# A change to a kernel

A Trainium2 kernel in raw Bass. Each change is traced through the code before it is run; then its result is given, and at the end why.

## The inputs

From the reference program:

~~~python
D_MODEL = 2048
BATCH = 1
SEQ = 256
DEPTH = 1
PLE_DIM = 256
D_MIX = D_MODEL
MLSTM_HEADS = 4
MLSTM_HEAD_DIM = (D_MIX // 2) // MLSTM_HEADS
MLSTM_WIDTH = MLSTM_HEADS * MLSTM_HEAD_DIM
MLSTM_CHUNK = 64
FOX_HEADS = 8
FOX_HEAD_DIM = (D_MIX - MLSTM_WIDTH) // FOX_HEADS
FOX_WIDTH = FOX_HEADS * FOX_HEAD_DIM
FOX_BLOCK = 128
D_FF = ((8 * D_MODEL // 3 + 255) // 256) * 256
CONV_WIDTH = 3
EPS = 1e-6
IN_SIZES = (MLSTM_WIDTH, MLSTM_WIDTH, MLSTM_WIDTH, MLSTM_WIDTH, MLSTM_HEADS, MLSTM_HEADS,
            FOX_WIDTH, FOX_WIDTH, FOX_WIDTH, FOX_HEADS)
IN_TOTAL = sum(IN_SIZES)
D_MIX_2 = D_MODEL
CONV_W = D_MIX_2 // 2
CONV_GROUPS = 16
GLA_HEADS = 4
GLA_DV = D_MIX_2 - CONV_W
HEAD_V = GLA_DV // GLA_HEADS
GLA_DK = GLA_DV // 2
HEAD_K = GLA_DK // GLA_HEADS
GATE_RANK = 16
GATE_TAU = 16
CHUNK = 64
CONV_K = 3
D_FF_2 = 5632
D_IN = 3 * CONV_W + 2 * GLA_DK + 2 * GLA_DV + GATE_RANK
_drawn_inputs = setup_inputs
def setup_inputs(seed=0):
    out = dict(first_inputs(seed))
    for name, value in second_inputs(seed + 1).items():
        if name != "x":
            out[name + "_2"] = value
    return out
def setup_inputs(seed=0):
    import zlib
    import numpy as np
    out = dict(_drawn_inputs(seed))
    spreads = {}
    factors = {'mlstm_out_g': 7.127,
     'fox_q_g': 8.0,
     'fox_k_g': 8.0,
     'ffn_norm_g': 3.949,
     'conv_b': 5.588,
     'ple_norm_g': 200.0,
     'b_mod_2': 4.752,
     'mix_pre_w_2': 12.787,
     'mix_post_w_2': 42.672,
     'gate_w2_2': 3.214,
     'gate_b_2': 200.0,
     'gla_norm_w_2': 200.0,
     'ffn_pre_w_2': 19.517,
     'ffn_post_w_2': 43.632}
    for name, (base, spread) in spreads.items():
        noise = np.random.default_rng([zlib.crc32(name.encode()), seed]).standard_normal(out[name].shape)
        drawn = base * np.exp(spread * noise) if base else spread * noise
        out[name] = __import__('jax').numpy.asarray(drawn.astype(out[name].dtype))
    for name, factor in factors.items():
        out[name] = (out[name] * factor).astype(out[name].dtype)
    return out
~~~

## The kernel

This version passes the check below. Parts that the changes do not touch are left out, as marked.

~~~python
from concourse import bass, mybir
F32 = mybir.dt.float32
F32R = mybir.dt.float32r
I32 = mybir.dt.int32
ALU = mybir.AluOpType
ACT = mybir.ActivationFunctionType
AX_X = mybir.AxisListType.X
P = 128
T = 256
D = 2048
KC = D // P
EPS = 1e-6
STRIP = 512
NB = STRIP // P
GK = 2
# ... lines 16 to 24 left out
MOD_HALVES = D // MOD_IN
# ... lines 26 to 28 left out
NORM_CHUNKS = (2, 2, 4, 4, 4)
# ... lines 30 to 43 left out
class Layer:
# ... lines 45 to 51 left out
        self.g0, self.n0, self.h0 = Layer.count_g, Layer.count_n, Layer.count_h
# ... lines 53 to 73 left out
    def mod_tiles(self, i, s, j):
        if self.mod is None:
            return ()
        if not self.unrolled:
            half = self.per_pair // 2
# ... lines 79 to 92 left out
    def end(self):
# ... lines 94 to 113 left out
class Steps:
    def __init__(self, eng, sem):
        self.eng, self.sem, self.n, self.i, self.per = eng, sem, 0, None, 0
    def mark(self, ins):
        ins.then_inc(self.sem, 1)
        self.n += 1
    def wait(self):
        self.eng.wait_ge(self.sem, self.n if self.i is None else self.i * self.per + (self.n - self.first * self.per))
    def do(self, ins):
        self.mark(ins)
        self.wait()
# ... lines 125 to 133 left out
def for_pairs(eng, layer, body, steps=None, per=0, peel=False):
# ... lines 135 to 146 left out
def two_block_kernel(nc, a, out):
    layers = plan_layers()
# ... lines 149 to 188 left out
    def sb(name, shape, dt=F32, over=None, skip=0):
        size = 4
        for n in shape[1:]:
            size *= n
        if over is None:
            offset = at[0]
            at[0] += -(-size // 32) * 32
        else:
            offset = place[over] + skip
        place[name] = offset
        return nc.alloc_sbuf_tensor_at(name, shape, dt, offset=offset)
# ... lines 200 to 204 left out
    xr = sb("xr", [P, 2, D])
# ... lines 206 to 216 left out
    c_row = sb("c_row", [P, D])
    conv_tmp = sb("conv_tmp", [P, NB, T], over="mod_w")
    ident = sb("ident", [P, P])
    ones = sb("ones", [P, P])
    causal = sb("causal", [P, P])
    causalT = sb("causalT", [P, P])
    up1_rstd = sb("up1_rstd", [P, T], over="causal")
    half = sb("half", [P, NB, T])
    act_out = sb("act_out", [P, NB, T])
# ... lines 226 to 232 stand in the diff
        return mix[:, :, :].rearrange("p b t -> p (b t)")[:, blk * T:blk * T + n]
    xn = mixcols(40, 2 * D).rearrange("p (t d) -> p t d", t=2)
    norm_diag = mixcols(40, T).rearrange("p (t n) -> p t n", t=2)
    shifted = mix[:, 0:16, :]
    sig = mixcols(16, 2 * D).rearrange("p (t d) -> p t d", t=2)
    z1 = mixcols(16, 2 * D).rearrange("p (t d) -> p t d", t=2)
    proj_made = mixcols(16, 2 * D).rearrange("p (t d) -> p t d", t=2)
    proj_back = mixcols(0, 2 * D).rearrange("p (t d) -> p t d", t=2)
    x_cols, p_cols = mix[:, 32:48, :], mix[:, 48:50, :]
    in1_diag = mixcols(56, T).rearrange("p (t n) -> p t n", t=2)
# ... lines 243 to 249 stand in the diff
        return stat[:, m, 0:8].rearrange("p (t k) -> p t k", k=4)[:, :, k0:k1]
    def mean_part(m):
        return stat[:, m, 8:10]
    def deviation(m, t=None):
        return stat[:, m, 10:12] if t is None else stat[:, m, 10 + t:11 + t]
    def rstd_of(m, t=None):
        return stat[:, m, 12:14] if t is None else stat[:, m, 12 + t:13 + t]
    def strip_cols(k):
        return slice(k * STRIP, (k + 1) * STRIP)
    OUTER = [(t, slice(h * (D // 2), (h + 1) * (D // 2))) for t in range(2) for h in range(2)]
# ... lines 260 to 275 left out
    evac_done = sem("evac_done")
    mod_full = [sem(f"mod_full{i}") for i in range(MOD_RING)]
    mod_used = sem("mod_used")
    names = """gain_loaded par_loaded c_loaded gate_loaded gate2_loaded p_loaded gw2_loaded consts
        proj_stored proj_loaded gated cleared pad2_zeroed masks_made
        cact_made row_sq y_sq var_made std_made hn_hi x_ready
        diag_made rstd_spread rstd_copied norm_diag_made xn_turned row_half gate_rstd gate_vec_made gate_vec_stored gain_row_loaded gain_row_0_loaded
        gate_hi gate_lo gate_ps gate_half gate_sum gate_ln gates_ready y_hi
        m_scores m_arg m_masked m_exp m_weighed m_num m_floor m_h m_sq m_ss m_var m_std m_og m_y
        f_sq f_var f_std f_scaled f_cols f_queries f_normed cols_turned cols_made
# ... lines 286 to 292 stand in the diff
    FOX_SQUARES = {(0, 3): ((0, 0, 0), (0, 0, 1)), (0, 4): ((0, 1, 0), (0, 1, 1)),
                   (2, 7): ((1, 0, 0),), (3, 0): ((1, 0, 1),), (3, 1): ((1, 1, 0),), (3, 4): ((1, 1, 1),)}
    FOX_NORM = {1: 0, 4: 1}
    FOX_PAIR = {2: 0, 3: 1, 5: 2, 6: 3}
# ... lines 297 to 329 left out
    g_sq, g_sd, g_one = mix[:, 76:78, :], mix[:, 78, :], mix[:, 84, :]
    g_cum = mix[:, 72:76, :]
    g_log = mix[:, 76:80, :]
    g_qk = mix[:, 60:68, :]
# ... lines 334 to 345 left out
    shift_m, scale_m, gate_m, shift_f, scale_f, gate_f = (modT[:, k * KC:(k + 1) * KC] for k in range(6))
# ... lines 347 to 349 left out
    with block as block:
        @block.sync
        def _(sp):
# ... lines 353 to 358 left out
            def stream(name):
                layer = layers[name]
                def pair(i):
                    for s in range(2):
                        for j in range(layer.G):
                            slot = layer.slot_int(i, s, j) if layer.unrolled else layer.slot(s, j)
                            sp.wait_ge(lo_made, layer.group(i, s, j) + 1)
                            sp.dma_start(w_raw[:, slot, :, :], source[name](i, s, j)).then_inc(w_full[slot], 16)
                            if name == "proj1" and (i, s) != (0, 0):
                                for k in {1: (0,), 2: (1,), 3: (2, 3)}[2 * i + s]:
                                    load_x(k)
                            if name == "in1a" and s == 0 and 1 <= j < 5:
                                load_rows(j - 1)
                for_pairs(sp, layer, pair)
# ... lines 373 to 380 left out
        def _(pool):
# ... lines 382 to 404 left out
            pool.dma_start(c_row[:, :], a["c_2"].broadcast_to([P, D])).then_inc(S["c_loaded"], 16)
            pool.wait_ge(evac_done, 2 + layers["proj1"].end)
            for k in range(4):
                pool.wait_ge(w_used, in1 + g16 + 1 + k)
                pool.dma_start(proj_rows[:, :, strip_cols(k)], proj_made[:, :, strip_cols(k)]).then_inc(S["proj_stored"], 16)
# ... lines 410 to 416 left out
            pool.wait_ge(evac_done, 2 + layers["down1"].end)
            pool.dma_start(g_raw2, a["gates_2"]).then_inc(S["gate2_loaded"], 16)
            pool.dma_start(gate_w2, a["gate_w2_2"][0]).then_inc(S["gw2_loaded"], 16)
            pool.wait_ge(evac_done, 2 + layers["in2"].n0 + 1)
# ... lines 421 to 433 left out
            pool.wait_ge(evac_done, 2 + layers["up2"].end)
# ... lines 435 to 437 left out
        def _(act):
            steps = Steps(act, S["act_step"])
            tally = Tally()
            def wait(name, by=1):
                act.wait_ge(S[name], tally.next(name, by))
# ... lines 443 to 453 left out
            def copy_half(layer, i, s):
# ... lines 455 to 458 left out
                nc.scalar.activation(half[:, :, :], PS[:, st:st + NB, T:2 * T], ACT.Copy).then_inc(half_made, 1)
            def stream(name, piece=None, side=None, evac=None, opening=None):
                layer = layers[name]
                def pair(i, first=False):
                    for s in range(2):
                        for j in range(layer.G):
                            if layer.lead > 1 and layer.last_strip(i, s):
                                if j == layer.G - layer.lead:
                                    evac(layer, i, s, 0)
                                if j == layer.G - 1:
                                    evac(layer, i, s, 1)
                            elif j == layer.G - 1:
                                if not layer.in_rows(i, s):
                                    copy_half(layer, i, s)
                                elif evac:
                                    evac(layer, i, s, None)
                            if not (layer.late and layer.from_end(i, s, j) == 1):
                                split_hi(layer, i, s, j)
                            if opening and s == 0 and (first or layer.unrolled and i == 0):
                                opening(j)
                            if piece and (s or not first):
                                piece(layer, i if s else i - 1, 1 - s, j)
                            if side:
                                side(2 * i + s, j)
                for_pairs(act, layer, pair, peel=piece is not None)
            def all_out(name):
                act.wait_ge(evac_done, 2 + layers[name].end)
            def row_squares(m, k, out=square_out):
                for t in range(2):
                    ins = nc.scalar.activation(out[:, t, :], xr[:, t, strip_cols(k)], ACT.Square, accum_out=part(m, t, k))
                ins.then_inc(S["row_sq"], 1)
            def half_squares(m, t, k, src, made, out=square_out):
                nc.scalar.activation(out[:, t, :], src, ACT.Square, accum_out=part(m, t, k)).then_inc(S[made], 1)
            def post_squares(m, half):
                def evac(layer, i, s, half_strip):
                    k = 2 * i + s
                    bank = 4 * ((layer.n0 + s) % 2)
                    for t in range(2) if half_strip is None else (half_strip,):
                        if half_strip == 0:
                            act.wait_ge(S["row_half"], half)
                        else:
                            act.wait_ge(w_used, layer.group(i, s, layer.G - 1) + 1 + RING)
                        half_squares(m, t, k, PS[:, bank + t, :], "y_sq")
# ... lines 502 to 511 stand in the diff
            def preload(func):
                steps.wait()
                steps.mark(nc.scalar.activation(table_of[:, :], ones[:, 0:1], func))
            def squares_beside(name, m):
                def side(n, j):
                    if n and j == 2:
                        act.wait_ge(evac_done, layers[name].n0 + n + 2)
                        row_squares(m, n - 1)
                return side
            def std(m, t=None):
                wait("var_made")
                nc.scalar.activation(deviation(m, t), deviation(m, t), ACT.Sqrt).then_inc(S["std_made"], 1)
# ... lines 524 to 535 left out
            def norm_start(name, gain, shift, after):
                norm_hi(name, gain, shift, 0)
                norm_hi(name, gain, shift, 1)
                late_hi(after)
                norm_hi(name, gain, shift, 2)
                def opening(j):
                    if j < 2:
                        norm_hi(name, gain, shift, 3 + j)
                return opening
# ... lines 545 to 578 left out
            def in1_norm(n, j):
                if (n, j) in ((0, 4), (0, 5)):
# ... lines 581 to 585 left out
                    ins.then_inc(S["row_sq"], 1)
# ... lines 587 to 622 left out
            def mixers1(n, j):
# ... lines 624 to 651 left out
                if n in MLSTM:
# ... lines 653 to 665 left out
                    if j == 6:
                        wait("m_h")
                        nc.scalar.activation(m_sq, mix[:, 2 * h:2 * h + 2, :], ACT.Square).then_inc(S["m_sq"], 1)
                for f, e, t in FOX_SQUARES.get((n, j), ()):
                    act.wait_ge(evac_done, 2 + layers["in1b"].n0 + 3 * f + e - 1)
                    for b in range(NB):
                        c = 2 * NB * t + NB * e + b
                        ins = nc.scalar.activation(fox_sq[:, c * P:(c + 1) * P], fox_rows(e, f, t, b), ACT.Square,
                                                   accum_out=fox_ss[:, c:c + 1])
# ... lines 675 to 683 left out
                if n == 11 and j == 5:
                    act.wait_ge(evac_done, layers["in1b"].n0 + n + 2)
# ... lines 686 to 714 left out
            def hidden(func, at, base):
                def piece(layer, i, s, j):
# ... lines 717 to 719 left out
                    if s == 1 and j == at:
                        act.wait_ge(S["h2_made"], i + (base + 1))
                        nc.scalar.activation(hs[:, bass.ds(i * NB, NB), 0:T], half[:, :, :], ACT.Copy).then_inc(S["h2_hi"], 1)
                return piece
            def down_side(up, piece):
                def side(n, j):
# ... lines 726 to 780 left out
            def load_gain(name, n, k):
                act.wait_ge(S["gate_vec_stored"], 16 * (k + 1))
                act.wait_ge(evac_done, 2 + layers[name].n0 + n)
                act.dma_start(gain_row, gate_rows[k:k + 1, strip_cols(n)].broadcast_to([P, STRIP])).then_inc(S["gain_row_loaded"], 16)
# ... lines 785 to 789 left out
            def mixers2(n, j):
# ... lines 791 to 793 left out
                if (n, j) == (1, 4):
                    wait("g_pre", GH)
# ... lines 796 to 798 left out
                if (n, j) == (1, 6):
                    nc.scalar.activation(g_log, g_log, ACT.Ln, bias=1.0).then_inc(S["g_ln"], 1)
                if n in GLA_DECAY and j == gla_first(n) + 2:
                    wait("g_arg")
                    nc.scalar.activation(g_qk, g_qk, ACT.Exp, scale=1.0 / GATE_TAU).then_inc(S["g_decay"], 1)
                if n in GLA_NORM and j == 3:
                    wait("g_var")
                    nc.scalar.activation(g_sd, g_sd, ACT.Sqrt).then_inc(S["g_std"], 1)
                if n in GLA_HEAD and j == 5:
                    h = GLA_HEAD[n]
                    wait("g_out")
                    nc.scalar.activation(g_sq.rearrange("p b t -> p (b t)"), PS[:, ps + 1, :], ACT.Square).then_inc(S["g_sq"], 1)
                    nc.scalar.activation(mixcols(48 + 2 * h, 2 * T), PS[:, ps + 1, :], ACT.Copy).then_inc(S["g_o"], 1)
                if n == 11 and j in (1, 2):
                    wait("c_y")
                    split_upper(0, NB * (j - 1), cf[j - 1])
                if (n, j) == (11, 3):
                    act.wait_ge(evac_done, layers["in2"].n0 + n + 2)
                    nc.scalar.activation(mix[:, 40:44, :], mix[:, 40:44, :], ACT.Silu).then_inc(S["r_silu"], 1)
# ... lines 818 to 821 left out
            wait("g_y")
            split_upper(8, 48)
            all_out("in2")
            nc.scalar.activation(mix[:, 44:48, :], mix[:, 44:48, :], ACT.Silu).then_inc(S["r_silu"], 1)
            wait("g_y")
            split_upper(12, 52)
            def out2_side(n, j):
                if j == 2:
# ... lines 830 to 840 stand in the diff
            stream("up2", piece=up2_piece, opening=up2_opening)
            down2_side = down_side("up2", up2_piece)
            def down2_beside(n, j):
                down2_side(n, j)
# ... lines 845 to 848 left out
                if (n, j) == (1, layers["down2"].G - 7):
                    act.dma_start(gain_row_0, gate_rows[1:2, strip_cols(0)].broadcast_to([P, STRIP])).then_inc(S["gain_row_0_loaded"], 16)
# ... lines 851 to 854 left out
        def _(dve):
            steps = Steps(dve, S["dve_step"])
            tally = Tally()
            V = nc.vector
            def wait(name, by=1):
                dve.wait_ge(S[name], tally.next(name, by))
            def mod_tile(layer, i, m):
# ... lines 862 to 864 left out
                V.scalar_tensor_tensor(w, w, 1.0, c, ALU.mult, ALU.mult,
                                       accum_out=mod_part[:, m % MOD_HALVES, bass.ds(block, 1)]).then_inc(mod_used, 1)
# ... lines 867 to 880 left out
            def stream(name, evac, per=0, piece=None, side=None, opening=None, early=None):
                layer = layers[name]
                def pair(i, first=False):
                    for s in range(2):
                        for j in range(layer.G):
                            ps = PS[:, 4 * ((layer.n0 + s) % 2):4 * ((layer.n0 + s) % 2) + NB, :]
                            if layer.lead > 1 and layer.last_strip(i, s):
                                if j == layer.G - layer.lead:
                                    evac(layer, i, s, ps, 0)
                                if j == layer.G - 1:
                                    evac(layer, i, s, ps, 1)
                            elif j == layer.G - 1 and evac:
                                if not layer.in_rows(i, s):
                                    dve.wait_ge(half_made, layer.halved(i, s))
                                evac(layer, i, s, ps, None)
                            if not (layer.late and layer.from_end(i, s, j) <= 2):
                                split_lo(layer, i, s, j)
                            if opening and s == 0 and (first or layer.unrolled and i == 0):
                                opening(j)
                            if early:
                                early(2 * i + s, j)
                            for m in layer.mod_tiles(i, s, j):
                                mod_tile(layer, i, m)
                            if piece and (s or not first):
                                piece(layer, i if s else i - 1, 1 - s, j)
                            if side:
                                side(2 * i + s, j)
                for_pairs(dve, layer, pair, steps, per, peel=piece is not None)
# ... lines 909 to 916 left out
            def to_listed(strips, rstd=None):
                def evac(layer, i, s, ps, _):
# ... lines 919 to 928 left out
                    elif rstd is None:
                        V.tensor_tensor(mix[:, blk:blk + NB, :], ps[:, :, 0:T], half[:, :, :], ALU.add).then_inc(evac_done, 1)
# ... lines 931 to 935 left out
            def to_rows(layer, i, s, ps, _):
                x = xr[:, :, strip_cols(2 * i + s)]
                strip_used(layer, i, s)
                V.tensor_tensor(x, x, ps[:, 0:2, :], ALU.add).then_inc(evac_done, 1)
            def early_mean(m):
                steps.do(V.tensor_reduce(mean_part(m), parts(m, 0, 3), AX_X, ALU.add))
                steps.do(V.tensor_scalar(mean_part(m), mean_part(m), 1.0 / D, EPS, ALU.mult, ALU.add))
            def last_mean(m, t=None):
                if t is None:
                    last, mean = parts(m, 3, 4)[:, :, 0], mean_part(m)
                else:
                    last, mean = part(m, t, 3), stat[:, m, 8 + t:9 + t]
                V.scalar_tensor_tensor(deviation(m, t), last, 1.0 / D, mean, ALU.mult, ALU.add).then_inc(S["var_made"], 1)
            def whole_mean(m, n):
                steps.do(V.tensor_reduce(mean_part(m), parts(m, 0, n), AX_X, ALU.add))
                V.tensor_scalar(deviation(m), mean_part(m), 1.0 / D, EPS, ALU.mult, ALU.add).then_inc(S["var_made"], 1)
# ... lines 952 to 958 stand in the diff
                    ins.then_inc(S["norm_diag_made"], 1)
                def lo(q):
                    c0, n = sum(NORM_CHUNKS[:q]), NORM_CHUNKS[q]
                    turned = norm_turned(name, q)
                    wait("hn_hi")
                    if q >= NORM_WHOLE:
                        V.tensor_tensor(xs[:, c0:c0 + n, T:2 * T], shifted[:, c0:c0 + n, :], xs[:, c0:c0 + n, 0:T].bitcast(F32),
                                        ALU.subtract).then_inc(S["x_ready"], 1)
                        return
                    for b in range(n):
                        ins = V.tensor_scalar(shifted[:, c0 + b, :], xs[:, c0 + b, 0:T].bitcast(F32), shift[:, c0 + b:c0 + b + 1], None,
                                              ALU.subtract)
                    steps.do(ins)
                    for b in range(n):
                        c = c0 + b
                        ins = V.scalar_tensor_tensor(xs[:, c, T:2 * T], turned[:, b, :], gain[:, c:c + 1], shifted[:, c, :],
                                                     ALU.mult, ALU.subtract)
# ... lines 976 to 984 stand in the diff
                    if j < 2:
                        lo(3 + j)
                return opening
            def scaled_lo(src, gain, k, at=int):
                wait("hn_hi")
                for b in range(NB):
                    c = NB * k + b
                    ins = V.scalar_tensor_tensor(xs[:, at(c), T:2 * T], src[:, b, :], par[:, PCOL[gain] + c:PCOL[gain] + c + 1],
# ... lines 993 to 1022 left out
            def to_store(layer, i, s, ps, _):
                k = 2 * i + s
                strip_used(layer, i, s)
                V.tensor_copy(proj_made[:, :, strip_cols(k)], PS[:, 2 * k:2 * k + 2, :]).then_inc(evac_done, 1)
# ... lines 1027 to 1030 left out
            def in1_norm(n, j):
                if (n, j) == (0, 0):
                    x_lo(3)
                if (n, j) == (0, 5):
                    wait("row_sq", 2)
# ... lines 1036 to 1044 left out
                if (n, j) == (1, 3):
# ... lines 1046 to 1051 left out
                    V.tensor_scalar(g, g, par[0:GATES, N_PAR:N_PAR + 1], None, ALU.add).then_inc(S["gate_sum"], 1)
# ... lines 1053 to 1091 left out
            def mlstm_var(ps):
                wait("m_ss")
                V.tensor_scalar(m_sd, PS[:, ps + 3, 0:T], 1.0 / MD, EPS, ALU.mult, ALU.add).then_inc(S["m_var"], 1)
# ... lines 1095 to 1105 left out
            def mixers1(n, j):
                ps = spare("in1b", n)
                if n in FOX_SUMS and j == 5:
                    wait("f_sq", 4)
                    V.tensor_scalar(fox_rstd, fox_ss, 1.0 / FD, EPS, ALU.mult, ALU.add).then_inc(S["f_var"], 1)
# ... lines 1111 to 1138 left out
                if n in MLSTM:
                    h = MLSTM[n]
                    if j == 1:
# ... lines 1142 to 1144 left out
                        V.scalar_tensor_tensor(m_w[:, 2 * P:3 * P], neg_M[:, P:2 * P], u_col(1, h), causalT[:, :],
                                               ALU.add, ALU.add).then_inc(S["m_masked"], 1)
# ... lines 1147 to 1235 left out
            def down_side(up, piece):
                def side(n, j):
# ... lines 1238 to 1268 left out
            def gate1_side(n, j):
                if (n, j) == (0, 1):
                    gate_operand_lo("gate1", 0, 3)
                    wait("row_sq")
                    last_mean(PLE)
                if (n, j) == (0, 3):
                    wait("std_made")
                    V.reciprocal(rstd_of(PLE), deviation(PLE)).then_inc(S["gate_rstd"], 1)
# ... lines 1277 to 1288 left out
            wait("row_sq", 3)
            early_mean(MIX2)
            wait("row_sq", 2)
# ... lines 1292 to 1294 left out
            def gla_decay(h, part):
# ... lines 1296 to 1301 left out
                if part == 1:
                    ins.then_inc(S["g_arg"], 1)
            def gla_decayed(h, part):
                if part == 0:
                    wait("g_decay")
# ... lines 1307 to 1310 left out
                if part == 1:
                    ins.then_inc(S["g_qk"], 1)
            def gla_merge(h, l, ps):
                bank, c0 = gla_place(l)
                if l == 0:
                    V.tensor_copy(g_sc[:, P:2 * P], PS[:, ps, 0:P]).then_inc(S["g_merged"], 1)
                    return
                mask = masks[:, l - 1:l, :] if l < 8 else ident[:, :].rearrange("p (k n) -> p k n", k=1)
                dve.wait_ge(S["g_merged"], 9 * h + l)
                V.copy_predicated(g_sc.rearrange("p (k n) -> p k n", n=P)[:, 0:3:2, :], mask.bitcast(I32).broadcast_to([P, 2, P]),
                                  PS[:, ps + bank, c0:c0 + T].rearrange("p (k n) -> p k n", n=P)).then_inc(S["g_merged"], 1)
            def gla_gate(f):
                wait("r_silu")
                o = mix[:, 48 + NB * f:52 + NB * f, :]
                V.tensor_tensor(o, o, mix[:, 40 + NB * f:44 + NB * f, :], ALU.mult).then_inc(S["g_y"], 1)
            def mixers2(n, j):
                ps = spare("in2", n)
                if (n, j) == (1, 2):
                    gate_add(ps, GATES2)
                    V.tensor_tensor(mix[0:16, 80, :], mix[0:16, 72, :], act_out[0:16, 1, :], ALU.add).then_inc(S["gates_ready"], 1)
                if (n, j) == (1, 4):
                    gb = pcols("gate_b_2", GH)
                    wait("g_lr")
                    for h in range(GH):
                        V.tensor_scalar(g_cum[:, h, :], PS[:, ps + 1 + h // 2, (h % 2) * T:(h % 2 + 1) * T], gb[:, h:h + 1], None,
                                        ALU.add).then_inc(S["g_pre"], 1)
                    steps.mark(V.memset(g_one, 1.0))
                if (n, j) == (1, 7):
                    wait("g_pre", GH)
                    wait("g_ln")
# ... lines 1341 to 1345 left out
                if (n, j) == (1, 3):
                    dve.wait_ge(evac_done, layers["in2"].n0 + n + 2)
# ... lines 1348 to 1350 left out
                if n in GLA_DECAY and 0 <= j - gla_first(n) - 3 < 2:
                    if j == gla_first(n) + 3:
                        dve.wait_ge(evac_done, layers["in2"].n0 + n + 2)
                    gla_decayed(GLA_DECAY[n], j - gla_first(n) - 3)
                if n in GLA_HEAD and j in (1, 3):
# ... lines 1356 to 1360 left out
                    wait("g_score")
                    for l in range(4) if j == 1 else range(4, 9):
                        gla_merge(h, l, ps)
                if n in GLA_NORM and j == 2:
                    wait("g_ss")
                    V.tensor_scalar(g_sd, PS[:, ps + 3, 0:T], 1.0 / GDV, EPS, ALU.mult, ALU.add).then_inc(S["g_var"], 1)
                if n in GLA_NORM and j == 5:
                    wait("g_std")
# ... lines 1369 to 1373 left out
                if n in CONV_HALF:
                    c0 = NB * CONV_HALF[n]
                    u, y, cw = mix[:, 8 + c0:12 + c0, :], mix[:, 16 + c0:20 + c0, :], pcols("conv_w_2", 24)
                    if j == 4:
                        dve.wait_ge(evac_done, layers["in2"].n0 + n + 2)
# ... lines 1379 to 1388 left out
                if n == 10 and j in (3, 4):
                    b = NB * (j - 3)
                    dve.wait_ge(evac_done, layers["in2"].n0 + n + 2)
                    V.tensor_tensor(mix[:, b:b + NB, :], mix[:, b:b + NB, :], mix[:, 16 + b:16 + b + NB, :], ALU.mult)\
                        .then_inc(S["c_y"], 1)
# ... lines 1394 to 1401 left out
            def over_tokens(row):
                return row.rearrange("p (b n) -> p b n", b=1).broadcast_to([P, 2, STRIP])
            def to_post(m, z, made, pieces):
                def outer(t):
                    for at_t, c in pieces:
                        if at_t == t:
                            V.scalar_tensor_tensor(xr[:, t, c], z[:, t, c], rstd_of(m, t), xr[:, t, c], ALU.mult, ALU.add)\
                                .then_inc(S[made], 1)
                def evac(layer, i, s, ps, t):
                    k = 2 * i + s
                    c = strip_cols(k)
                    if t is None and m == POSTF and k == 0:
                        wait("y_sq", 2)
                        V.tensor_copy(z[:, :, c], ps[:, 0:2, :]).then_inc(evac_done, 1)
                        return
                    if t is None:
                        wait("gain_row_loaded", 16)
                        wait("y_sq", 2)
                        V.tensor_tensor(z[:, :, c], ps[:, 0:2, :], over_tokens(gain_row), ALU.mult).then_inc(evac_done, 1)
                        if k == 2:
                            early_mean(m)
                        return
                    if t == 0:
                        wait("gain_row_loaded", 16)
                    wait("y_sq")
                    last_mean(m, t)
                    ins = V.tensor_tensor(z[:, t, c], ps[:, t, :], gain_row, ALU.mult)
                    if t == 0:
                        steps.mark(ins)
                    else:
                        ins.then_inc(evac_done, 1)
                    rstd(m, t)
# ... lines 1434 to 1444 stand in the diff
                if j == 0:
                    conv_params("ffn_conv_w_2", i * NB + s * FB, 3, 2 * FB)
                if j < 2 or (j == 2 and s == 1):
                    steps.do(conv(half, dst, j))
                elif j == 2:
                    conv(half, dst, j).then_inc(evac_done, 1)
# ... lines 1451 to 1456 left out
            def down2_beside(n, j):
# ... lines 1458 to 1462 left out
                if (n, j) == (2, 1):
                    wait("gain_row_0_loaded", 16)
                    dve.wait_ge(evac_done, 2 + layers["down2"].n0 + 1)
# ... lines 1466 to 1469 left out
        def _(pe):
            tally = Tally()
            M = nc.tensor.matmul
            def wait(name, by=1):
                pe.wait_ge(S[name], tally.next(name, by))
            def all_out(name):
                pe.wait_ge(evac_done, 2 + layers[name].end)
            operands_before = {"in1a": 0, "in2": 3 * (KC // NB),
                               "up2": 3 * (KC // NB) + len(NORM_CHUNKS)}
            def stream(name, x, ready=None, first=None, chunks=(4, 4, 4, 4), side=None, norm=False, opening=None):
                layer = layers[name]
                last_k = layer.G * GK - 1
                def pair(i, turn=False):
                    for s in range(2):
                        bank = 4 * ((layer.n0 + s) % 2)
# ... lines 1485 to 1487 left out
                            bank = 2 * n
                        else:
                            pe.wait_ge(evac_done, 3 if (name, s) == ("in1a", 0) else n + 1)
                        for j in range(layer.G):
# ... lines 1492 to 1498 stand in the diff
                                continue
                            apart = (turning or name == "in1a" and s == 0) and j < APART
                            n_chunk = next(q for q in range(len(chunks)) if sum(chunks[:q + 1]) > GK * j) if apart else None
                            if not apart:
                                pe.wait_ge(lo_made, layer.group(i, s, j) + (1 + RING))
                            if ready is not None and s == 0 and not apart:
                                for n_chunk in range(len(chunks)):
                                    if sum(chunks[:n_chunk]) == GK * j:
                                        pe.wait_ge(S["x_ready"], ready + n_chunk + 1)
                            def rows_half(t, j):
                                slot = layer.slot_int(i, s, j)
                                for k in range(GK):
# ... lines 1511 to 1513 left out
                                    begin, end = (j, k) == (0, 0), (j, k) == (layer.G - 1, GK - 1)
# ... lines 1515 to 1543 left out
                            if not layer.in_rows(i, s):
                                cs = [GK * j + k for k in range(GK)]
                                begin, end = j == 0, j == layer.G - 1
# ... lines 1547 to 1552 left out
                                def all_hi():
                                    for b in range(NB):
                                        for k in range(GK):
                                            ins = M(PS[:, bank + b, :], w_hi[:, slot, k, b * P:(b + 1) * P], x(cs[k]),
                                                    start=begin and k == 0, stop=end and k == GK - 1)
# ... lines 1558 to 1561 left out
                                            ins = M(PS[:, bank + b, 0:T], w_lo[:, slot, k, b * P:(b + 1) * P], x(cs[k])[:, 0:T],
                                                    start=False, stop=False)
                                    return ins
                                if apart:
# ... lines 1566 to 1571 stand in the diff
                                    ins = high_by(slice(T, 2 * T))
                                elif j % 2:
                                    all_lo()
                                    ins = all_hi()
# ... lines 1576 to 1598 left out
                wait("p_ready")
                by(1, w_hi, False, False)
                pe.wait_ge(lo_made, 1 + RING)
                by(0, w_lo, False, True).then_inc(w_used, 1)
# ... lines 1603 to 1608 stand in the diff
                        ins = M(turned[:, b, t * P:(t + 1) * P], xr[:, t, (c0 + b) * P:(c0 + b + 1) * P], norm_diag[:, t, :],
                                start=True, stop=True)
                ins.then_inc(S["xn_turned"], 1)
            def keep_running(name, n):
                pe.wait_ge(evac_done, layers[name].n0 + 1)
                for _ in range(n):
                    M(PS[:, 4 * (layers[name].n0 % 2) + 1, 0:P], ones[:, :], ident[:, :], start=True, stop=True)
# ... lines 1616 to 1622 left out
            def turn_gain(name, n, gain):
                wait("gate_vec_made")
                nc.tensor.transpose(PS[0:KC, spare(name, n) + 2, 0:P], gain, ident[:, :]).then_inc(S["gain_turned"], 1)
# ... lines 1626 to 1644 left out
            def in1_norm(n, j):
# ... lines 1646 to 1648 left out
                if (n, j) == (1, 1):
                    pe.wait_ge(evac_done, layers["in1a"].n0 + 3)
                    wait("diag_made")
                    spread_rstd(ps + 2)
                if (n, j) == (1, 2):
                    wait("rstd_copied")
                    pe.wait_ge(evac_done, layers["in1a"].n0 + 3)
# ... lines 1656 to 1690 left out
            def mixers1(n, j):
                ps = spare("in1b", n)
                if j == 1:
                    pe.wait_ge(evac_done, layers["in1b"].n0 + n + 2)
# ... lines 1695 to 1748 left out
            def mixers1_end(n, j):
                if (n, j) == (0, layers["out1"].G - 1):
                    pe.wait_ge(S["m_var"], MH)
                if n and j == 3:
                    pe.wait_ge(evac_done, layers["out1"].n0 + n + 2)
# ... lines 1754 to 1769 left out
            def after_up(up, n, j):
                if n == 0 and GK * (j + 1) == FB - NB:
                    pe.wait_ge(evac_done, 2 + layers[up].end)
            def down1_side(n, j):
                after_up("up1", n, j)
                if n and j == 3:
                    pe.wait_ge(evac_done, layers["down1"].n0 + n + 2)
# ... lines 1777 to 1786 left out
            def mixers2(n, j):
                ps = spare("in2", n)
                if j == 1:
                    pe.wait_ge(evac_done, layers["in2"].n0 + n + 2)
# ... lines 1791 to 1795 left out
                if (n, j) == (1, 4):
# ... lines 1797 to 1801 left out
                    ins.then_inc(S["g_lr"], 1)
                if n in GLA_HEAD and j in (1, 3):
                    h = GLA_HEAD[n]
                    if j == 1:
                        wait("g_qk")
                    else:
                        pe.wait_ge(S["g_merged"], 9 * h + 4)
# ... lines 1809 to 1817 left out
                    ins.then_inc(S["g_score"], 1)
                if n in GLA_HEAD and j == 5:
                    h = GLA_HEAD[n]
                    values = turned_values(32 + NB * (h // 2))
                    wait("g_merged", 9)
# ... lines 1823 to 1825 left out
                    ins.then_inc(S["g_out"], 1)
                if n in GLA_NORM and j == 1:
                    wait("g_sq")
                    for v in range(2):
                        ins = M(PS[:, ps + 3, 0:T], ones[:, :], g_sq[:, v, :], start=(v == 0), stop=(v == 1))
                    ins.then_inc(S["g_ss"], 1)
                if (n, j) == (11, 3):
                    turn_gain("in2", 11, gate_m)
                if j == layers["in2"].G - 1:
                    if n == 11:
                        wait("gain_copied")
                    if n == 1:
                        wait("g_pre", GH)
                    if n in GLA_HEAD:
                        wait("g_o")
                    if n in GLA_NORM:
                        pe.wait_ge(S["g_var"], GLA_NORM[n] + 1)
# ... lines 1843 to 1849 stand in the diff
                if (n, j) == (1, 13):
                    pe.wait_ge(evac_done, 2 + layers["down2"].n0 + 1)
                    turn_gain("down2", 1, gate_f)
                if (n, j) == (1, layers["down2"].G - 1):
                    wait("gain_copied")
            stream("down2", blocks_of(hs), side=down2_side)
# ... lines 1856 to 1892 left out
~~~

## The check

Each version is built for the chip and then run in the instruction-level simulator with its race detector on. The run must end, and the outputs must be finite and agree with the reference within bounds. A version can fail by a data race, a semaphore race, a deadlock, NaN or inf, wrong values, a read of memory that it has not written, or a refusal by the build. The simulator fills memory that was never written with NaN and refuses most reads of bytes that still belong to an earlier tile. The race detector takes semaphore waits and drains, with what follows from them, as order. Queue order serves between TensorE's matmuls and transposes, except in the row-tile case below; on another engine it does not order a compute instruction's write after an earlier compute instruction's read, whatever the distance. It also counts as data races, when nothing orders them, two engines on one PSUM bank and 32-partition quadrant, reads included; two matmuls from different row tiles of one tiling mode into one bank and quadrant; and two Pool instructions in which different Q7 cores both read or both write the same 16 partitions, the cores being counted from each operand's start partition. A wait on an engine's compute instruction covers its earlier compute instructions. Most reads of SBUF or PSUM bytes last written under another tensor's name are refused, padding included.

## Change 1, to the kernel above

~~~diff
--- before.py
+++ after.py
@@ -226,7 +226,7 @@
     conv_p = sb("conv_p", [P, 4, NB])
     table_of = sb("table_of", [P, 1])
     fox_qk_g = sb("fox_qk_g", [P, 1])
-    stat = sb("stat", [P, 7, 16])
+    stat = sb("stat", [P, 10, 16])
     gain_turned = sb("gain_turned", [KC, P])
     PS = nc.alloc_psum_tensor("PS", [P, 8, STRIP], F32)
     def mixcols(blk, n):
@@ -243,7 +243,11 @@
     square_out = act_out[:, :, :].rearrange("p (t b) n -> p t (b n)", t=2)
     gain_row = half[:, 2:4, :].rearrange("p a n -> p (a n)")
     gain_row_0 = half[:, 0:2, :].rearrange("p a n -> p (a n)")
-    IN1, FFN1, PLE, MIX2, POST2, FFN2, POSTF = range(7)
+    IN1, FFN1, PLE, MIX2, POST2, FFN2, POSTF, Z_Z, X_Z, X_X = range(10)
+    cross_out = half[:, 0:2, :].rearrange("p a n -> p (a n)")
+    def chunk_cols(q):
+        c, n = sum(NORM_CHUNKS[:q]), NORM_CHUNKS[q]
+        return slice(c * P, (c + n) * P)
     def part(m, t, k):
         return stat[:, m, 4 * t + k:4 * t + k + 1]
     def parts(m, k0, k1):
@@ -286,7 +290,7 @@
         gain_turned gain_copied gate_rows_stored neg_F_loaded neg_M_loaded neg_FM_loaded
         f_logits f_max f_exp f_probs f_turned f_copied f_out f_ready
         conv_made gelu_made h2_made h2_hi p_hi p_ready
-        c_y r_silu g_lr g_pre g_ln g_arg g_decay g_qk g_score g_merged g_out g_sq g_o g_ss g_var g_std g_y
+        z_made z_sq x_chunk_made c_y r_silu g_lr g_pre g_ln g_arg g_decay g_qk g_score g_merged g_out g_sq g_o g_ss g_var g_std g_y
         embedded mixed res_made stored dve_step act_step""".split()
     S = {n: sem(n) for n in names}
     FOX_SUMS = {0: 0, 3: 1}
@@ -502,10 +506,6 @@
                         if half_strip is not None:
                             std(m, t)
                 return evac
-            def outer_squares(m, k):
-                wait("mixed")
-                t, c = OUTER[k]
-                nc.scalar.activation(xn[:, t, c], xr[:, t, c], ACT.Square, accum_out=part(m, t, k % 2)).then_inc(S["row_sq"], 1)
             def late_hi(name):
                 layer = layers[name]
                 split_hi(layer, layer.pairs - 1, 1, layer.G - 1)
@@ -830,11 +830,19 @@
                     load_gain("out2", n, 0)
                 if (n, j) == (2, 1):
                     preload(ACT.Sqrt)
-                if (n, j) == (3, 5):
-                    outer_squares(FFN2, 0)
-            stream("out2", side=out2_side, evac=post_squares(POST2, 2))
-            for k in range(1, 4):
-                outer_squares(FFN2, k)
+                if n and j == 3:
+                    act.wait_ge(evac_done, 2 + layers["out2"].n0 + n)
+                    for t in range(2):
+                        ins = nc.scalar.activation(xn[:, t, strip_cols(n - 1)], z1[:, t, strip_cols(n - 1)], ACT.Square,
+                                                   accum_out=part(Z_Z, t, n - 1))
+                    ins.then_inc(S["z_sq"], 1)
+            y_squares = post_squares(POST2, 2)
+            def out2_squares(layer, i, s, t):
+                y_squares(layer, i, s, t)
+                if t is not None:
+                    wait("z_made")
+                    half_squares(Z_Z, t, 3, z1[:, t, strip_cols(3)], "z_sq", xn[:, :, strip_cols(3)])
+            stream("out2", side=out2_side, evac=out2_squares)
             std(FFN2)
             up2_opening = norm_start("up2", scale_f, shift_f, "out2")
             up2_piece = hidden(ACT.Silu, 4, layers["up1"].pairs)
@@ -952,7 +960,7 @@
             def rstd(m, t=None):
                 wait("std_made")
                 steps.do(V.reciprocal(rstd_of(m, t), deviation(m, t)))
-            def norm_start(name, gain, shift, after):
+            def norm_start(name, gain, shift, after, sum_chunk=None):
                 def factor_diagonals():
                     for t in range(2):
                         ins = V.tensor_scalar(norm_diag[:, t, :], ident[:, :], rstd_of(m, t), None, ALU.mult)
@@ -976,9 +984,16 @@
                     ins.then_inc(S["x_ready"], 1)
                 m = {"in2": MIX2, "up2": FFN2}[name]
                 factor_diagonals()
+                if sum_chunk:
+                    sum_chunk(1)
+                    sum_chunk(2)
                 lo(0)
                 lo(1)
+                if sum_chunk:
+                    sum_chunk(3)
                 late_lo(after, 2)
+                if sum_chunk:
+                    sum_chunk(4)
                 lo(2)
                 late_lo(after, 1)
                 def opening(j):
@@ -1434,11 +1449,67 @@
                     dve.wait_ge(evac_done, 2 + layer.n0 + k + t)
                     outer(t)
                 return evac
-            stream("out2", to_post(POST2, z1, "mixed", OUTER))
-            wait("row_sq", 4)
-            whole_mean(FFN2, 2)
-            rstd(FFN2)
-            up2_opening = norm_start("up2", scale_f, shift_f, "out2")
+            def add_post(t, c):
+                return V.scalar_tensor_tensor(xr[:, t, c], z1[:, t, c], rstd_of(POST2, t), xr[:, t, c], ALU.mult, ALU.add)
+            def cross_sum(t, k):
+                c = strip_cols(k)
+                return V.scalar_tensor_tensor(cross_out, z1[:, t, c], 1.0, xr[:, t, c], ALU.mult, ALU.mult, accum_out=part(X_Z, t, k))
+            def squares_early():
+                wait("z_sq", 3)
+                steps.do(V.tensor_reduce(mean_part(Z_Z), parts(Z_Z, 0, 3), AX_X, ALU.add))
+                steps.mark(V.tensor_scalar(mean_part(Z_Z), mean_part(Z_Z), 1.0 / D, None, ALU.mult))
+                steps.do(V.tensor_reduce(mean_part(X_Z), parts(X_Z, 0, 3), AX_X, ALU.add))
+                steps.mark(V.tensor_scalar(mean_part(X_Z), mean_part(X_Z), 2.0 / D, None, ALU.mult))
+                steps.do(V.tensor_reduce(mean_part(X_X), parts(MIX2, 0, 4), AX_X, ALU.add))
+                steps.do(V.tensor_scalar(mean_part(X_X), mean_part(X_X), 1.0 / D, EPS, ALU.mult, ALU.add))
+            def sum_var(t):
+                r = rstd_of(POST2, t)
+                zz, xz, xx = (stat[:, m, 8 + t:9 + t] for m in (Z_Z, X_Z, X_X))
+                steps.mark(V.scalar_tensor_tensor(xz, part(X_Z, t, 3), 2.0 / D, xz, ALU.mult, ALU.add))
+                wait("z_sq")
+                steps.do(V.scalar_tensor_tensor(zz, part(Z_Z, t, 3), 1.0 / D, zz, ALU.mult, ALU.add))
+                steps.do(V.scalar_tensor_tensor(xz, zz, r, xz, ALU.mult, ALU.add))
+                steps.do(V.scalar_tensor_tensor(xx, xz, r, xx, ALU.mult, ALU.add))
+                return V.tensor_scalar(deviation(FFN2, t), xx, EPS, None, ALU.max)
+            def to_mixed(layer, i, s, ps, t):
+                k = 2 * i + s
+                c = strip_cols(k)
+                if t is None:
+                    wait("gain_row_loaded", 16)
+                    wait("y_sq", 2)
+                    V.tensor_tensor(z1[:, :, c], ps[:, 0:2, :], over_tokens(gain_row), ALU.mult).then_inc(evac_done, 1)
+                    dve.wait_ge(evac_done, 2 + layer.n0 + k + 1)
+                    for u in range(2):
+                        steps.do(cross_sum(u, k))
+                    if k == 2:
+                        early_mean(POST2)
+                    return
+                if t == 0:
+                    wait("gain_row_loaded", 16)
+                wait("y_sq")
+                last_mean(POST2, t)
+                V.tensor_tensor(z1[:, t, c], ps[:, t, :], gain_row, ALU.mult).then_inc(S["z_made"], 1)
+                rstd(POST2, t)
+                wait("z_made")
+                if t == 0:
+                    steps.mark(cross_sum(t, k))
+                    steps.mark(add_post(0, strip_cols(0)))
+                    steps.mark(sum_var(0))
+                else:
+                    cross_sum(t, k).then_inc(evac_done, 1)
+                    dve.wait_ge(evac_done, 2 + layer.end)
+                    sum_var(1).then_inc(S["var_made"], 1)
+                    steps.do(add_post(1, chunk_cols(0)))
+                    rstd(FFN2)
+            def out2_side(n, j):
+                if (n, j) == (3, 3):
+                    squares_early()
+            def up2_sum(q):
+                if q > 1:
+                    add_post(0, chunk_cols(q))
+                add_post(1, chunk_cols(q)).then_inc(S["x_chunk_made"], 1)
+            stream("out2", to_mixed, side=out2_side)
+            up2_opening = norm_start("up2", scale_f, shift_f, "out2", up2_sum)
             def up2_piece(layer, i, s, j):
                 base = layers["up1"].pairs
                 dst = act_out if s == 0 else conv_tmp
@@ -1492,7 +1563,7 @@
                             slot = layer.slot_int(i, s, j) if layer.unrolled else layer.slot(s, j)
                             turning = norm and (turn or layer.unrolled and i == 0) and s == 0
                             if turning and j == 0:
-                                for q in range(3):
+                                for q in range(2 if name == "up2" else 3):
                                     turn_normed(name, q)
                             if name == "proj1" and n == 0:
                                 project_first(layer)
@@ -1566,6 +1637,8 @@
                                     pe.wait_ge(hi_made, layer.group(i, s, j) + 1)
                                     pe.wait_ge(S["hn_hi"], operands_before[name] + n_chunk + 1)
                                     high_by(slice(0, T))
+                                    if turning and name == "up2" and j == 0:
+                                        turn_normed(name, 2)
                                     pe.wait_ge(lo_made, layer.group(i, s, j) + (1 + RING))
                                     all_lo()
                                     pe.wait_ge(S["x_ready"], ready + n_chunk + 1)
@@ -1603,6 +1676,8 @@
             def turn_normed(name, q):
                 if q == 0:
                     wait("norm_diag_made")
+                elif name == "up2":
+                    wait("x_chunk_made")
                 c0, turned = sum(NORM_CHUNKS[:q]), norm_turned(name, q)
                 for b in range(NORM_CHUNKS[q]):
                     for t in range(2):
@@ -1843,7 +1918,7 @@
             keep_running("in2", 15)
             stream("in2", blocks_of(xs), ready=16, chunks=NORM_CHUNKS, side=mixers2, norm=True)
             stream("out2", lambda c: cf[c // NB][:, c % NB, :] if c < 2 * NB else xs[:, c, :], ready=21)
-            keep_running("up2", 26)
+            keep_running("up2", 18)
             stream("up2", blocks_of(xs), ready=25, chunks=NORM_CHUNKS, norm=True)
             def down2_side(n, j):
                 after_up("up2", n, j)
~~~

### Trace

1. The diff, in order.
 - `stat` grows from 7 to 10 rows of 16 fp32, which is 192 bytes per partition.
 - Rows `Z_Z, X_Z, X_X` = 7, 8, 9, `cross_out` = `half[:, 0:2]` and `chunk_cols` are added.
 - Semaphores `z_made`, `z_sq`, `x_chunk_made` are added.
 - ScalarE: `outer_squares` goes. Squares of `z1` into `xn`, with accumulators in row 7, come in.
 - VectorE: `norm_start` takes `sum_chunk`. `to_post(POST2, ...)` becomes `to_mixed`, `squares_early`, `sum_var`, `up2_sum`.
 - TensorE: chunk 2 of up2 is turned later, each turn with q > 0 waits `x_chunk_made`, and `keep_running` drops to 18.

2. Algebra. The new row is x + r·z, so its mean square is xx + r·(2xz + r·zz), all over D. `squares_early` leaves zz = sum/D, xz = 2·sum/D and xx = sum/D + EPS. `sum_var` adds strip 3 of zz and xz, forms `zz*r + xz`, then `xz*r + xx`. That is the right expression, with a floor of EPS. The four parts of `MIX2` supply xx; `early_mean(MIX2)` after `wait("row_sq", 3)` shows they are strip squares of `xr`.

3. Is each column of `xr` updated exactly once? Chunks are columns 0:256, 256:512, 512:1024, 1024:1536 and 1536:2048. For t = 0, `strip_cols(0)` covers chunks 0 and 1, and `up2_sum(q)` with q = 2, 3, 4 covers the others. For t = 1, the evacuation covers chunk 0 and `up2_sum` q = 1..4 the rest. Both are complete and without overlap.

4. Does a cross sum read `xr` before the update? Strips 0 to 2 are summed at their own evacuations, each closed by `steps.do`. The (0,3) sum reads columns 1536:2048 while `add_post(0, strip_cols(0))` writes 0:512, so they are disjoint. The (1,3) sum is waited for by `dve.wait_ge(evac_done, 2 + layer.end)` before anything of t = 1 is written.

5. `xn` and `z1`. z1 occupies mix blocks 16 to 31; xn 40 to 55. At n = 1, j = 3 ScalarE waits `2 + n0 + 1`, the evacuation of strip 0, which stands later in VectorE's queue than the out2 operand reads of blocks 48 and up. It then writes strip 0 of xn. For strip 3, `wait("z_made")` orders the read of z1. `norm_diag` at block 40 is written after VectorE has taken all five `z_sq` counts (3 + 1 + 1). ScalarE gives 3 side increments and 2 from the evacuation, so the counts agree.

6. `cross_out` overlaps half rows 0 and 1, while gain_row uses rows 2 and 3. The earlier `half` reads by VectorE's evacuation in in2 carry `evac_done`, and `dve.wait_ge(evac_done, 2 + layer.n0 + k + 1)` stands before the first cross sum. Later writes of `half` come behind out2's final `evac_done`, which the (1,3) sum itself increments. This closes.

7. Can ScalarE and VectorE block each other in the last strip? VectorE at t = 0: wait `y_sq`, increment `var_made`, write z1, wait `std_made`, wait `z_made`, cross sum, then wait `z_sq`. ScalarE at t = 0: `y_sq`, `std(POST2, 0)`, wait `z_made`, then increment `z_sq`. Each wait has its source earlier. At t = 1 the same holds, and the last `var_made` from `sum_var(1)` meets `std(FFN2)`. There is no cycle here.

8. TensorE in up2. q = 0 waits `norm_diag_made`; q = 1 needs one `x_chunk_made`, given by `sum_chunk(1)` before `lo(0)`. q = 2 follows `high_by(slice(0, T))`; its chunk count is given by `sum_chunk(2)`, also before `lo(0)`. ScalarE's first two `norm_hi` need only turns 0 and 1. Four increments stand against the waits for q = 1..4; the calls for 3 and 4 are in lines left out. The t = 0 `add_post` precedes the incrementing t = 1 one, so the wait covers both.

9. Now the chain inside t = 0 of `to_mixed`:
 `steps.mark(cross_sum(t, k))`
 `steps.mark(add_post(0, strip_cols(0)))`
 `steps.mark(sum_var(0))`
 `mark` only increments; it does not wait. The cross sum writes `part(X_Z, 0, 3)`, stat row 8 column 3, through `accum_out`. Python evaluates `sum_var(0)` before its outer mark, and its first instruction is `steps.mark(V.scalar_tensor_tensor(xz, part(X_Z, t, 3), 2.0 / D, xz, ...))`. Does a wait stand between the writer and this reader? The last ones, `rstd(POST2, t)` and `wait("z_made")`, precede the cross sum. With the step count at N before it, the cross sum makes N+1, add_post N+2 and the reader N+3; the first wait for any of these is in the `steps.do` of zz, after the reader has been issued. `wait("z_sq")` is also after the reader.

10. Does the interposed `add_post` close this? The Trainium skill's VectorE page says that its pipeline flush does not make a same-engine read after write safe. It measured that one intervening VectorE op removed the stale read on silicon. That is a hardware observation; the check takes semaphore waits and drains as order, and neither stands here. The t = 1 branch does wait on `evac_done` before `sum_var(1)`, so only t = 0 is open.

11. Could that make values wrong first? A stale column would be the unwritten strip-3 accumulator, but with one op between, a stale value is less likely than a report of the unordered pair. The other new accesses close in steps 3 to 8. The forecast is a data race on `part(X_Z, 0, 3)` between the accumulator write of `cross_sum(0, 3)` and the first read in `sum_var(0)`, present on every schedule. What remains uncertain is whether the detector accepts queue distance for a read after a write.

Verdict before the run: it fails with a data race (chance of passing: 32 in 100).

### Result

The version failed with a data race.

~~~text
RaceCondition: Single-core race (core 0)
READ(stat_79) without proper synchronization with prior op WRITE(stat_79) which is DVE instruction #1552, but this READ is only synchronized with DVE instructions through #1551.
Prior Instruction I-6115 : DVE TensorScalarPtr wait:S[z_made]>=1 out=[dt.float32@half_74_set:[[1024, 128], [1, 512]], dt.float32@stat_79_set+131:[[160, 128], [1, 1]]] in=[dt.float32@mix_56_set+5632:[[22528, 128], [1, 512]], 1, dt.float32@xr_54_set+1536:[[4096, 128], [1, 512]]] op0=AluOpType.mult reverse0=False op1=AluOpType.mult reverse1=False apply_transpose=False is_tensor_scalar_addr=False is_scalar_tensor_tensor=True is_tensor_tensor_scan=False negate_second_output=False  update:S[dve_step]++1
Current Instruction I-6117 : DVE TensorScalarPtr out=[dt.float32@stat_79_set+136:[[160, 128], [1, 1]]] in=[dt.float32@stat_79_set+131:[[160, 128], [1, 1]], 0.0009765625, dt.float32@stat_79_set+136:[[160, 128], [1, 1]]] op0=AluOpType.mult reverse0=False op1=AluOpType.add reverse1=False apply_transpose=False is_tensor_scalar_addr=False is_scalar_tensor_tensor=True is_tensor_tensor_scan=False negate_second_output=False  update:S[dve_step]++1
~~~

## Trying a fix

Step 9 found this fault. Instruction #1552 (I-6115) is `cross_sum(0, 3)`, whose accumulator writes `stat` element 131 = 8*16 + 3; I-6117 is the first operation of `sum_var(0)`, reading 131. VectorE is synchronized only through #1551, so a wait must precede that reader.

~~~diff
--- before.py
+++ after.py
@@ -1494,5 +1494,5 @@
                 if t == 0:
                     steps.mark(cross_sum(t, k))
-                    steps.mark(add_post(0, strip_cols(0)))
+                    steps.do(add_post(0, strip_cols(0)))
                     steps.mark(sum_var(0))
                 else:
~~~

`steps.do` adds a wait for the current `dve_step` count, which includes both the cross sum and `add_post`, before `sum_var(0)` issues. No increment is added, so counts and space stay as they were, and the wait depends only on work already issued by VectorE. The t = 1 branch already waits on `evac_done`. The remaining risk is a later fault around `xn`, the moved turn of chunk 2 or lines left out. Chance of passing: 83 in 100.

The patched version passed the check.

The run confirms that the missing wait was the fault and that no further one shows in the simulator; the patched version was not run on a chip. The patch cures the fault and keeps the change whole. It gives up the overlap of `add_post(0, strip_cols(0))` with the start of `sum_var(0)`. By the code, a `steps.do` on the cross sum would also serve, with `add_post` left unwaited; that form was not run.

## Why change 1 failed

The rule, stated in the message, is that a VectorE read must be synchronized with the instruction that wrote the bytes. Before the change ScalarE wrote the partial sums, and `wait("row_sq", 4)` stood before `whole_mean(FFN2, 2)` read them.

Harm on a chip is unclear, and the faulty version was not run on one. The Trainium skill's VectorE page measured stale reads between consecutive VectorE instructions and found that one intervening VectorE instruction removed them; here `add_post` stands between the writer and the reader.

The trace in hindsight. Step 9 decided it, and the message confirms its writer, reader and missing wait. Step 10 rightly refused to let the intervening `add_post` count as order. The result settles step 11's open doubt: the detector does not accept queue distance for this read after a write. Step 8 rested partly on left-out lines for the turns of chunks 3 and 4. The trace named no second fault, and the pass of the patched version fits its closures of the remaining accesses in the simulator.

To carry over. When a VectorE instruction writes bytes, through its output or through `accum_out`, that a later VectorE instruction reads, check that a semaphore wait covering the writer, or a drain, stands before the first reader. A `mark` with an unrelated instruction between them is not such a wait.
